# A change to a kernel

A Trainium2 kernel in raw Bass. Each change is traced through the code before it is run; then its result is given, and at the end why.

## The inputs

From the reference program:

~~~python
D_MODEL = 1024
BATCH = 1
SEQ = 1024
DEPTH = 1
DEC_BATCH = 8
DEC_SEQ = 16
PAST_LEN = 128
CHUNK = 64
MIX_WIDTH = D_MODEL
RMS_EPS = 1e-6
R_HEAD_DIM = 64
R_WIDTH = MIX_WIDTH // 2
R_HEADS = R_WIDTH // R_HEAD_DIM
R_DECAY_LORA = 64
R_AAA_LORA = 64
R_GATE_LORA = 160
P_RWKV = 3 * R_WIDTH + R_DECAY_LORA + R_AAA_LORA + R_GATE_LORA
R_SPLITS = (R_WIDTH, 2 * R_WIDTH, 3 * R_WIDTH, 3 * R_WIDTH + R_DECAY_LORA,
            3 * R_WIDTH + R_DECAY_LORA + R_AAA_LORA)
LN_X_EPS = 64e-5
L2_EPS = 1e-12
A_HEAD_DIM = 64
A_WIDTH = MIX_WIDTH - R_WIDTH
A_HEADS = A_WIDTH // A_HEAD_DIM
A_KV_HEADS = 2
A_GROUP = A_HEADS // A_KV_HEADS
A_KV_WIDTH = A_KV_HEADS * A_HEAD_DIM
A_SCALE = A_HEAD_DIM ** -0.5
WINDOW = 128
W_CHUNKS = WINDOW // CHUNK
BAND = (W_CHUNKS + 1) * CHUNK
P_TOTAL = P_RWKV + A_WIDTH + 2 * A_KV_WIDTH
PEER_HEADS = 8
PEER_QDIM = 256
PEER_HALF = PEER_QDIM // 2
N_KEYS = 128
N_EXPERTS = N_KEYS * N_KEYS
PEER_TOPK = 16
PEER_BLOCK = 256
~~~

The reference program's inputs, by name, type and shape:

~~~text
x_prompt: float32 [1, 1024, 1024]
x_sample: float32 [8, 16, 1024]
state_rwkv_shift: float32 [1, 8, 1, 1824]
state_rwkv_wkv: float32 [1, 8, 8, 64, 64]
cache_swa_k: float32 [1, 8, 128, 2, 64]
cache_swa_v: float32 [1, 8, 128, 2, 64]
norm_mix_g: float32 [1, 1024]
w_in: float32 [1, 1024, 2592]
rwkv_mu: float32 [1, 1824]
rwkv_w0: float32 [1, 512]
rwkv_w2: float32 [1, 64, 512]
rwkv_a0: float32 [1, 512]
rwkv_a2: float32 [1, 64, 512]
rwkv_g2: float32 [1, 160, 512]
rwkv_k_k: float32 [1, 512]
rwkv_k_a: float32 [1, 512]
rwkv_r_k: float32 [1, 8, 64]
rwkv_ln_w: float32 [1, 512]
rwkv_ln_b: float32 [1, 512]
attn_sinks: float32 [1, 8]
attn_out_g: float32 [1, 512]
w_out: float32 [1, 1024, 1024]
norm_ffn_g: float32 [1, 1024]
peer_w_q: float32 [1, 1024, 2048]
peer_key1: float32 [1, 128, 128]
peer_key2: float32 [1, 128, 128]
peer_down: float32 [1, 16384, 1024]
peer_up: float32 [1, 16384, 1024]
norm_final_g: float32 [1024]
~~~

## The kernel

This version passes the check below. Parts that the changes do not touch are left out, as marked.

~~~python
import math
from contextlib import ExitStack
import numpy as np
import concourse.bass as bass
from concourse import mybir
F32 = mybir.dt.float32
U32 = mybir.dt.uint32
ALU = mybir.AluOpType
ACT = mybir.ActivationFunctionType
AX = mybir.AxisListType
P = 128
D = 1024
SEQ = 1024
SAMPLES, STEPS = 8, 16
TOKENS = SEQ + SAMPLES * STEPS
TILES = TOKENS // P
PROMPT_TILES = SEQ // P
HEADS, HD = 8, 64
RW = HEADS * HD
LORA = 64
GLORA = 160
P_RWKV = 3 * RW + 2 * LORA + GLORA
Q0, K0, V0 = P_RWKV, P_RWKV + RW, P_RWKV + RW + 128
P_TOTAL = V0 + 128
KC = D // P
PAIRS = HEADS // 2
RMS_EPS = 1e-6
LN_EPS = 64e-5
L2_EPS = 1e-12
SCALE = HD ** -0.5
PGROUPS = 6
PG = P_TOTAL // PGROUPS
EXPERTS = 128 * 128
TOPK = 16
SLOTS = 8 * TOPK
MASK2, MASKN, IND, RC_COLS = 0, 256, 384, 392
TRI_X, TRI_I, TRI_S = MASK2, MASK2 + P, MASKN
DECAY = -math.exp(-0.5)
RKC, LNW, LNB, OUTG, SINK = 0, RW, 2 * RW, 3 * RW, 4 * RW
BC_COLS = 4 * RW + HEADS
NEG = -1e30
W0_ROW, A0_ROW, KK_ROW = 32, 64, 96
DVE_LINKS = 54
DVE_LINKS_SAMPLE = 63
ROUTE_LINKS = 37
END_LINKS = 4
class Signal:
    def __init__(self, ctx, nc, name, per=1, first=None):
        self.sem, self.per, self.first = ctx.enter_context(nc.semaphore(name)), per, first or per
    def due(self, t, k):
        return k if isinstance(t, int) and t == 0 else t * self.per + (self.first - self.per + k)
    def of(self, t):
        return self.first if isinstance(t, int) and t == 0 else self.per
class Link:
    def __init__(self, eng, ended, t):
        self.eng, self.ended, self.t, self.n = eng, ended, t, 0
    def __call__(self, ins):
        self.n += 1
        ins.then_inc(self.ended.sem, 1)
        self.eng.wait_ge(self.ended.sem, self.ended.due(self.t, self.n))
    def hold(self, ins, passed):
        self.n += 1
        ins.then_inc(self.ended.sem, 1)
        self.eng.wait_ge(self.ended.sem, self.ended.due(self.t, self.n)).then_inc(passed.sem, 1)
    def close(self):
        assert self.n == self.ended.of(self.t), (self.ended.sem, self.n, self.ended.of(self.t))
def row(vec):
    return vec.rearrange("(a n) -> a n", a=1)
def prepare(nc, A, C, W, spare, ps):
    with ExitStack() as ctx:
        def sb(name, shape, dt=F32):
            return ctx.enter_context(nc.sbuf_tensor("pj_" + name, shape, dt))
        def signal(name, per=1):
            return Signal(ctx, nc, name, per)
        gain = sb("gain_col", [P, KC])
        ident = C["ident"]
        x = sb("x_in", [P, 3, D])
        junk = sb("squares", [P, D])
        ssq = sb("ssq_a", [P, TILES])
        hT_s = sb("hT_s", [P, KC, P])
        pbuf = sb("proj_sb", [P, P_TOTAL])
        rstd = W["rstd"]
        hT = lambda j: W["hT"][:, j - 1, :, :] if j else hT_s[:, :, :]
        psT = ps[:, 0:2, :].rearrange("p b (k n) -> p (b k) n", n=P)
        psP = ps[:, 2:2 + PGROUPS, :]
        x_row = lambda j: (TILES - 1 if j == 0 else j - 1) * P
        const_loaded = signal("const_a_loaded")
# ... lines 88 to 94 left out
        rstd_ready = signal("rstd_ready")
        transposed = signal("transposed")
        hT_ready = signal("hT_ready")
        proj_done = signal("proj_done")
        act_evac = signal("act_evac")
        dve_evac = signal("dve_evac")
        zeroed = signal("zeroed")
        stored = signal("proj_stored")
        parts = [[(0, KC, W["w"][:, 0, :, :])], [(0, KC, W["w"][:, 1, :, :])]] + spare
        w_of = lambda g, k: next(buf[:, k - at, :] for at, n, buf in parts[g] if at <= k < at + n)
        out = A["proj"]
        w_in = A["w_in"].rearrange("(k p) n -> p k n", p=P)
        block = ctx.enter_context(nc.Block())
        @block.sync
        def _(sp):
            def load(j):
                if j >= 3:
                    sp.wait_ge(squared.sem, j - 2)
                    sp.wait_ge(transposed.sem, j - 2)
                sp.dma_start(x[:, j % 3, :], A["x"][x_row(j):x_row(j) + P, :]).then_inc(x_loaded[j % 3].sem, 16)
            load(0)
            sp.dma_start(ident[:, :], A["ident"]).then_inc(const_loaded.sem, 16)
            sp.dma_start(gain[:, :], A["norm_mix_col"]).then_inc(const_loaded.sem, 16)
            for g in range(PGROUPS):
                for at, n, buf in parts[g]:
                    sp.dma_start(buf, w_in[:, at:at + n, g * PG:(g + 1) * PG]).then_inc(w_in_loaded[g].sem, 16)
                if g < 2:
                    load(g + 1)
            for j in range(3, TILES):
                load(j)
            sp.wait_ge(zeroed.sem, 1)
            sp.dma_start(out[0:P, :], pbuf[:, :]).then_inc(stored.sem, 16)
            sp.dma_start(A["p_moved"][0:1, :], pbuf[0:1, 0:P_RWKV]).then_inc(stored.sem, 16)
            later = constant_loads(A, C)
            for dst, src in later:
                sp.dma_start(dst, src).then_inc(later_loaded.sem, 16)
            sp.wait_ge(act_evac.sem, 3)
            sp.wait_ge(dve_evac.sem, 3)
            sp.dma_start(out[P + SEQ:P + TOKENS, :], pbuf[:, :]).then_inc(stored.sem, 16)
            sp.wait_ge(later_loaded.sem, 16 * len(later))
            sp.wait_ge(later_zeroed.sem, len(constant_zeros(C)))
            sp.wait_ge(stored.sem, 48)
        @block.gpsimd
        def _(pool):
            for n, z in enumerate(constant_zeros(C)):
                pool.memset(z, 0.0).then_inc(later_zeroed.sem, 1)
                pool.wait_ge(later_zeroed.sem, n + 1)
        @block.scalar
        def _(act):
            for j in range(TILES):
                act.wait_ge(x_loaded[j % 3].sem, 16 * (j // 3 + 1))
                if j:
                    act.wait_ge(squared.sem, j)
                act.activation(junk[:, :], x[:, j % 3, :], ACT.Square,
                               accum_out=ssq[:, j:j + 1]).then_inc(squared.sem, 1)
                act.wait_ge(var_ready.sem, j + 1)
                act.activation(rstd[:, j:j + 1], ssq[:, j:j + 1], ACT.Sqrt).then_inc(std_ready.sem, 1)
            act.wait_ge(rstd_ready.sem, 1)
            act.wait_ge(stored.sem, 32)
            for g in range(0, PGROUPS, 2):
                act.wait_ge(proj_done.sem, g + 1)
                act.activation(pbuf[:, g * PG:(g + 1) * PG], psP[:, g, 0:PG], ACT.Copy,
                               scale=rstd[:, 0:1]).then_inc(act_evac.sem, 1)
        @block.vector
        def _(dve):
            dve.memset(pbuf[:, :], 0.0).then_inc(zeroed.sem, 1)
            dve.wait_ge(const_loaded.sem, 32)
            for j in range(TILES):
                dve.wait_ge(squared.sem, j + 1)
                dve.tensor_scalar(ssq[:, j:j + 1], ssq[:, j:j + 1], 1.0 / D, RMS_EPS,
                                  ALU.mult, ALU.add).then_inc(var_ready.sem, 1)
                dve.wait_ge(transposed.sem, j + 1)
                for k in range(0, KC, 4):
                    dve.tensor_tensor(hT(j)[:, k:k + 4, :], psT[:, k:k + 4, :],
                                      gain[:, k:k + 4].unsqueeze(2).to_broadcast([P, 4, P]),
                                      ALU.mult).then_inc(hT_ready.sem, 1)
                dve.wait_ge(std_ready.sem, j + 1)
                dve.reciprocal(rstd[:, j:j + 1], rstd[:, j:j + 1]).then_inc(rstd_ready.sem, 1)
            dve.wait_ge(rstd_ready.sem, TILES)
            dve.wait_ge(stored.sem, 32)
            for g in range(1, PGROUPS, 2):
                dve.wait_ge(proj_done.sem, g + 1)
                dve.tensor_scalar(pbuf[:, g * PG:(g + 1) * PG], psP[:, g, 0:PG],
                                  rstd[:, 0:1], None, ALU.mult).then_inc(dve_evac.sem, 1)
        @block.tensor
        def _(pe):
            pe.wait_ge(const_loaded.sem, 32)
            def transposes(j):
                pe.wait_ge(x_loaded[j % 3].sem, 16 * (j // 3 + 1))
                if j:
                    pe.wait_ge(hT_ready.sem, 2 * j)
                for k in range(KC):
                    last = pe.transpose(psT[:, k, :], x[:, j % 3, k * P:(k + 1) * P], ident[:, :])
                last.then_inc(transposed.sem, 1)
            transposes(0)
            transposes(1)
            for g in range(PGROUPS):
                pe.wait_ge(w_in_loaded[g].sem, 16 * len(parts[g]))
                for k in range(KC):
                    last = pe.matmul(psP[:, g, 0:PG], hT_s[:, k, :], w_of(g, k), start=k == 0, stop=k == KC - 1)
                last.then_inc(proj_done.sem, 1)
                transposes(g + 2)
            transposes(TILES - 1)
CAND = [(0, 1, 0, 4), (1, 1, 0, 2), (2, 2, 0, 1),
        (0, 1, 4, 4), (1, 1, 2, 2), (2, 2, 1, 1), (4, 4, 0, 1),
        (0, 1, 8, 8), (1, 1, 4, 4), (2, 1, 2, 3), (3, 1, 2, 2), (4, 1, 1, 2), (5, 3, 1, 1), (8, 8, 0, 1)]
NCAND = sum(n * m for _, n, _, m in CAND)
RING = 11
DIAGS = 8
VECTOR_CREDIT = 8
WRING = 6
MARKS = 71
BEGIN, LAST, END = 6, 7, MARKS + 4
STAGES = ((6, 2, 0.2), (7, 4, 0.2),
# ... lines 209 to 218 left out
ADD_LAG, PE_LAG = 1, 2
def stage_tables():
    upto, share, first, done = [0] * BEGIN, {}, BEGIN, 0
# ... lines 222 to 225 left out
        first, done = last + 1, done + slots
    vector, owed = [], 0.0
    for s in range(SLOTS):
        mark = min(next(m for m, n in enumerate(upto) if n > s) + ADD_LAG, END)
# ... lines 230 to 234 left out
SLOTS_UPTO, ON_VECTOR = stage_tables()
ON_PE = [s for s in range(SLOTS) if s not in ON_VECTOR]
class Experts:
    def __init__(self, *work, last):
        self.work, self.last, self.mark, self.done = work, last, BEGIN - 1, [0] * len(work)
    def upto(self, mark, table=SLOTS_UPTO):
        while self.mark < mark:
            self.mark += 1
            for n, (run, lag) in enumerate(self.work):
                end = table[max(0, min(self.mark - lag, len(table) - 1))]
                if end > self.done[n]:
                    run(range(self.done[n], end))
                    self.done[n] = end
    def finish(self):
        self.upto(END + PE_LAG)
        assert all(n == SLOTS for n in self.done)
        self.last()
    def alone(self):
        table = [0] * BEGIN + list(range(1, SLOTS + 1))
        self.upto(len(table) - 1 + PE_LAG, table)
        self.last()
class Turn:
    def __init__(self, ahead, experts):
        self.ahead, self.experts, self.mark = ahead, experts, 0
    def upto(self, mark):
        while self.mark < mark:
            self.mark += 1
            if self.ahead and self.mark < BEGIN:
                self.ahead.upto(MARKS + self.mark)
            if self.ahead and self.mark == BEGIN:
                self.ahead.upto(END + PE_LAG)
            if self.ahead and self.mark == LAST:
                self.ahead.finish()
            self.experts.upto(self.mark)
PROJECTIONS = PROMPT_TILES * PGROUPS
SPLITS = PROMPT_TILES * -(-P_RWKV // PG)
PROJECTION_STAGES = ((1, 1), (2, 1), (4, 0), (7, 3), (16, 6), (25, 6), (28, 3), (38, 9), (48, 4), (60, 8), (MARKS, 7))
def projection_table():
    upto, first, done = [0], 1, 0
    for last, parts in PROJECTION_STAGES:
        upto += [round(done + parts * (m - first + 1) / (last - first + 1)) for m in range(first, last + 1)]
        first, done = last + 1, done + parts
    assert done == PROJECTIONS
    return upto
PROJECTIONS_UPTO = projection_table()
class Projections:
    def __init__(self, run, lag):
        self.run, self.lag, self.done = run, lag, 0
    def upto(self, mark):
        end = max(self.done, PROJECTIONS_UPTO[max(0, mark - self.lag)])
        self.run(range(self.done, end))
        self.done = end
    def finish(self):
        self.upto(MARKS + self.lag)
class Alone:
    def upto(self, mark):
        pass
def constants(nc, ctx):
    sb = lambda name, shape: ctx.enter_context(nc.sbuf_tensor("cn_" + name, shape, F32))
# ... lines 294 to 305 left out
def constant_loads(A, C):
    loads = [(C["ident2"][:, :], A["ident2"]), (C["rc"][:, :], A["rc"][1]),
             (C["w2a2"][0:LORA, 0:RW], A["w2"]), (C["w2a2"][LORA:P, RW:], A["a2"]),
             (C["g2a"][:, :], A["g2"][0:P, :]), (C["g2b"][0:GLORA - P, :], A["g2"][P:GLORA, :]),
             (C["g2b"][W0_ROW:W0_ROW + 1, :], row(A["w0"])), (C["g2b"][A0_ROW:A0_ROW + 1, :], row(A["a0"])),
             (C["g2b"][KK_ROW:KK_ROW + 1, :], row(A["k_k"])),
             (C["keysT"][:, 0, :], A["key1T"]), (C["keysT"][:, 1, :], A["key2T"]),
             (C["iota"][:, :], row(A["iota"]).to_broadcast([P, NCAND]))]
    for name, at, n in (("r_k", RKC, RW), ("ln_w", LNW, RW), ("ln_b", LNB, RW), ("out_g", OUTG, RW),
                        ("sinks", SINK, HEADS)):
        loads.append((C["bc"][:, at:at + n], row(A[name]).to_broadcast([P, n])))
    return loads
def constant_zeros(C):
    return (C["w2a2"][0:LORA, RW:], C["w2a2"][LORA:P, 0:RW])
def mix_and_route(nc, A, C):
    with ExitStack() as ctx:
        def sb(name, shape, dt=F32):
            return ctx.enter_context(nc.sbuf_tensor("mx_" + name, shape, dt))
        def flag(name, per=1, first=None):
            return Signal(ctx, nc, name, per, first)
        ident, ident2, rc, bc, w2a2, g2a, g2b, keysT, iota, G, H = (C[n] for n in (
# ... lines 327 to 330 left out
        sa = sb("sa", [P, 2, RW])
# ... lines 332 to 336 left out
        bk = sb("bk", [P, 2, RW])
        arT = sb("arT", [P, PAIRS, 2 * P])
        bkT = sb("bkT", [P, 2, PAIRS, P])
# ... lines 340 to 342 left out
        S = sb("S", [P, PAIRS, HD])
# ... lines 344 to 348 left out
        stat = sb("stat", [P, 4])
        def part(buf, at, shape):
            names = "abcd"[:len(buf.shape) - 1]
            flat = buf[tuple([slice(None)] * len(buf.shape))]
            if len(buf.shape) > 2:
                flat = flat.rearrange(f"p {' '.join(names)} -> p ({' '.join(names)})")
            n = math.prod(shape)
            flat = flat[:, at:at + n]
            if len(shape) == 2:
                flat = flat.rearrange("p (a b) -> p a b", b=shape[1])
            if len(shape) == 3:
                flat = flat.rearrange("p (a b c) -> p a b c", b=shape[1], c=shape[2])
            return flat
# ... lines 362 to 364 left out
        X = part(p_cur, 0, (HEADS, P))
        rpT = part(p_cur, HEADS * P, (PAIRS, P))
        mu, p_kept, p_sample = part(ex, 0, (P_RWKV,)), part(ex, 0, (P_RWKV,)), part(fac, 0, (P_RWKV,))
# ... lines 368 to 385 left out
        ps = ctx.enter_context(nc.psum_tensor("mx_ps", [P, 8, 512], F32))
# ... lines 387 to 390 left out
        GB = (0, 1, 4, 5)
        consts = flag("mix_consts")
        copied = flag("copied")
        ones_ready = flag("ones_ready")
        late_consts = flag("late_consts")
        tile_end = flag("mix_tile_end", 3, 4)
        p_in = flag("p_in", 16)
        prev_in = flag("prev_in", 16)
        prev_fix = flag("prev_fix")
        prev_rest = flag("prev_rest")
        vec_in = flag("vec_in", 16, 16 * 2)
        q_in = flag("q_in", 16)
        kv_in = flag("kv_in", 16)
# ... lines 404 to 497 left out
        proj = A["proj"]
        def mix_sync(sp, t, m, src):
            sample = m["sample"]
            if not sample:
                sp.wait_ge(w_used.sem, w_used.due(t, 0))
            if sample:
                sp.dma_start(p_sample, proj[bass.ds(P + src, P), 0:P_RWKV]).then_inc(p_in.sem, 16)
                sp.dma_start(xs[STEPS:P, :], proj[bass.ds(P - 1 + src + STEPS, P - STEPS), 0:P_RWKV])\
                  .then_inc(prev_in.sem, 16)
                sp.dma_start(xs[1:STEPS, :], proj[bass.ds(P + src, STEPS - 1), 0:P_RWKV]).then_inc(prev_rest.sem, 16)
                sp.dma_start(mu, row(A["mu"]).to_broadcast([P, P_RWKV])).then_inc(vec_in.sem, 16)
            else:
                sp.dma_start(xs[:, :], A["p_moved"][bass.ds(src, P), :]).then_inc(prev_in.sem, 16)
                sp.dma_start(p_kept, A["p_kept"][bass.ds(src, P), :]).then_inc(p_in.sem, 16)
            sp.dma_start(kac, row(A["k_a"]).to_broadcast([P, RW])).then_inc(vec_in.sem, 16)
            if sample:
                sp.wait_ge(prev_in.sem, prev_in.due(t, 16))
                sp.wait_ge(prev_rest.sem, 16)
                sp.dma_start(xs[0:P:STEPS, :], A["state_shift"]).then_inc(prev_fix.sem, 16)
                for b in range(SAMPLES):
                    sp.dma_start(m["kv"][:, b, 0:P], A["cache_k"][b]).then_inc(kv_in2.sem, 16)
                    sp.dma_start(m["kv"][:, b, P:2 * P], A["cache_v"][b]).then_inc(kv_in2.sem, 16)
                sp.dma_start(m["kv"][:, SAMPLES, :], proj[bass.ds(P + src, P), K0:P_TOTAL]).then_inc(kv_in.sem, 16)
                sp.dma_start(m["amask"][:, :], A["mask_sample"]).then_inc(mask_in.sem, 16)
                for b in range(SAMPLES):
                    for o in range(2):
                        sp.dma_start(m["S"](b)[o * HD:(o + 1) * HD, :, :],
                                     A["state_wkvT"][b, o]).then_inc(s_loaded.sem, 16)
            else:
                sp.dma_start(m["kv"][:, :, :], proj[bass.ds(src, 2 * P), K0:P_TOTAL]
                             .rearrange("(n p) c -> p n c", p=P)).then_inc(kv_in.sem, 16)
                sp.dma_start(m["amask"][:, :], A["mask_prompt"][bass.ds(src, P), :]).then_inc(mask_in.sem, 16)
        def queries_sync(sp, t, src):
            sp.wait_ge(factors.sem, factors.due(t, 5))
            sp.dma_start(q_rows, proj[bass.ds(P + src, P), Q0:K0]).then_inc(q_in.sem, 16)
        def mix_scalar(act, t, m, slots):
            sample, nk, width = m["sample"], m["nk"], m["width"]
# ... lines 535 to 551 left out
            act.wait_ge(lora_out.sem, lora_out.due(t, 1))
            act.activation(sa[:, :, :], ps[:, 1:3, :], ACT.Sigmoid).then_inc(sig_ready.sem, 1)
            slots.upto(5)
            act.wait_ge(cum_done.sem, cum_done.due(t, 1))
            act.activation(ex[:, 1, :], bank(4), ACT.Exp, scale=DECAY).then_inc(exps_ready.sem, 1)
            act.activation(ex[:, 2, :], bank(5), ACT.Exp, scale=-DECAY).then_inc(exps_ready.sem, 1)
            act.activation(ex[:, 0, :], bank(5), ACT.Exp, scale=DECAY).then_inc(exps_ready.sem, 1)
# ... lines 559 to 570 left out
            for i in range(m["applied"] - 1):
# ... lines 572 to 576 left out
                if i < m["applied"] - 2:
                    ins = act.activation(pw[:, (i + 1) % 2, :, :], blocks(banks(4, 2), P), ACT.Copy)
                ins.then_inc(sq_ready.sem, 1)
            slots.upto(17)
            act.wait_ge(y0_out.sem, y0_out.due(t, 1))
            act.activation(y[:, :], bank(3), ACT.Copy).then_inc(y0_ready.sem, 1)
            for n in range(m["maps"]):
                slots.upto(18 + n)
# ... lines 585 to 595 left out
            act.activation(qT[:, :, :], blocks(bank(1), P), ACT.Copy)
            act.activation(m["keyT"], banks(m["kt_bank"], 3)[:, 0:nk * P], ACT.Copy).then_inc(qkT_ready.sem, 1)
            for h in range(HEADS):
                d = h % 2
                slots.upto(29 + h)
                act.wait_ge(max_ready.sem, max_ready.due(t, h + 1))
                act.activation(m["sc"][d], m["sc"][d], ACT.Exp, bias=ast[:, 2, h:h + 1],
                               scale=SCALE, accum_out=ast[:, 3, h:h + 1]).then_inc(pr_ready.sem, 1)
                act.wait_ge(prT_out.sem, prT_out.due(t, h + 1))
                act.activation(m["prT"][d], bank(m["prT_bank"][d])[:, 0:width],
                               ACT.Copy).then_inc(prT_ready.sem, 1)
            slots.upto(37)
            act.wait_ge(sink_in.sem, sink_in.due(t, 1))
# ... lines 609 to 612 left out
        def mix_vector(dve, t, m, slots):
            link = Link(dve, dve_link, t)
            sample, nk, width = m["sample"], m["nk"], m["width"]
            B = lambda c, n: bc[:, c:c + n]
            h3 = lambda ap: ap.rearrange("p (h c) -> p h c", c=HD)
            blocks = lambda ap, n: ap.rearrange("p (a n) -> p a n", n=n)
            per_head = lambda ap: ap.unsqueeze(2).to_broadcast([P, HEADS, HD])
            r, k, vv = (xs[:, n * RW:(n + 1) * RW] for n in range(3))
            slots.upto(1)
            dve.wait_ge(p_in.sem, p_in.due(t, 16))
            dve.wait_ge(prev_in.sem, prev_in.due(t, 16))
            dve.wait_ge(vec_in.sem, vec_in.due(t, vec_in.of(t)))
            if sample:
                dve.wait_ge(prev_fix.sem, 16)
                link(dve.tensor_tensor(xs[:, :], xs[:, :], p_sample, ALU.subtract))
                link(dve.tensor_tensor(xs[:, :], xs[:, :], mu, ALU.mult))
            dve.tensor_tensor(xs[:, :], xs[:, :], p_sample if sample else p_kept, ALU.add).then_inc(xs_ready.sem, 1)
            dve.wait_ge(xs_ready.sem, xs_ready.due(t, 1))
            dve.wait_ge(kkc_out.sem, kkc_out.due(t, 1))
# ... lines 632 to 652 left out
            dve.wait_ge(exps_ready.sem, exps_ready.due(t, 3))
            dve.tensor_tensor(fac[:, 1, :], r, ex[:, 0, :], ALU.mult).then_inc(factors.sem, 1)
            dve.tensor_tensor(fac[:, 2, :], work2, ex[:, 2, :], ALU.mult).then_inc(factors.sem, 1)
            dve.tensor_tensor(fac[:, 3, :], k2, ex[:, 2, :], ALU.mult).then_inc(factors.sem, 1)
            slots.upto(6)
            dve.wait_ge(exps_ready.sem, exps_ready.due(t, 4))
            for n, f in enumerate((work2, k2)):
                if sample:
                    link(dve.tensor_tensor(bk[:, n, :], f[:, :], ex[:, 3, :], ALU.mult))
                    dve.tensor_scalar(m["bk_odd"][:, n, :], bk[:, n, :], m["rowm"][:, 1:2], None, ALU.mult)
                    ins = dve.tensor_scalar(bk[:, n, :], bk[:, n, :], m["rowm"][:, 0:1], None, ALU.mult)
                else:
                    ins = dve.tensor_tensor(bk[:, n, :], f[:, :], ex[:, 3, :], ALU.mult)
            ins.then_inc(factors.sem, 1)
            m2 = rc[:, MASK2:MASK2 + 2 * P].unsqueeze(1).to_broadcast([P, PAIRS, 2 * P])
            at = 8
# ... lines 669 to 689 left out
            if sample:
# ... lines 691 to 693 left out
                ins = dve.tensor_tensor(rpT, rpT, cm(0), ALU.mult)
            ins.then_inc(rp_ready.sem, 1)
            def decays(n):
                dve.wait_ge(exps_ready.sem, exps_ready.due(t, 5))
                first = m["column"](n)
                step = m["column"](n + 1) - first
                of = pc[:, :, first:first + 3 * step + 1:step].rearrange("p q n -> p n q").unsqueeze(3)
                link(dve.tensor_tensor(G[:, :, :, :], of.to_broadcast([P, 4, PAIRS, HD]),
                                       ident2[:, :].unsqueeze(1).unsqueeze(1).to_broadcast([P, 4, PAIRS, HD]), ALU.mult))
            def state_map(n):
                if n >= 4:
                    b = m["column"](n)
                    link(dve.tensor_tensor(G[:, n % 4, :, :], pc[:, :, b:b + 1].to_broadcast([P, PAIRS, HD]),
                                           ident2[:, :].unsqueeze(1).to_broadcast([P, PAIRS, HD]), ALU.mult))
                dve.wait_ge(gh_out.sem, gh_out.due(t, n + 1))
                dve.tensor_tensor(G[:, n % 4, :, :], G[:, n % 4, :, :], blocks(ps[:, GB[n % 4], 0:256], HD), ALU.add)\
                   .then_inc(g_ready.sem, 1)
            def next_state(n):
                dve.wait_ge(st_out.sem, st_out.due(t, n + 1))
                dve.wait_ge(h_ready.sem, h_ready.due(t, n + 1))
                dve.tensor_tensor(m["S"](m["column"](n)), blocks(ps[:, 2, 0:256], HD), H[:, n % 4, :, :],
                                  ALU.add)\
                   .then_inc(s_ready.sem, 1)
# ... lines 717 to 815 left out
            def products(left, o, first, done):
                for q in range(PAIRS):
                    last = pe.matmul(ps[:, first + q // 2, (q % 2) * 256:(q % 2) * 256 + 256],
                                     left[half(o), q, :], arT[half(o), q, :], start=True, stop=True)
                last.then_inc(done.sem, 1)
# ... lines 821 to 892 left out
            def state_product(n):
                for q in range(PAIRS):
                    for o in range(2):
                        last = pe.matmul(ps[half(o), 2, q * HD:(q + 1) * HD], G[half(o), n % 4, q, :],
                                         m["S"](m["column"](n))[half(o), q, :],
                                         start=True, stop=True, tile_position=(o * HD, o * HD))
                last.then_inc(st_out.sem, 1)
# ... lines 900 to 986 left out
        def w_block(n):
            return A["w_out"][n * P:(n + 1) * P, :] if n < KC else A["w_q"][n - KC]
        def route_sync(sp, t, xrow):
            sp.wait_ge(y_done.sem, y_done.due(t, 1))
            if t >= 2:
                sp.wait_ge(y_stored.sem, y_stored.due(t - 2, 16))
            sp.dma_start(x2_of(t), A["x"][bass.ds(xrow, P), :]).then_inc(x_in.sem, 16)
            sp.dma_start(gain, row(A["norm_ffn"]).to_broadcast([P, D])).then_inc(gain_in.sem, 16)
            for n in range(24):
                if n >= WRING:
                    sp.wait_ge(w_used.sem, w_used.due(t, n - WRING + 1))
                sp.dma_start(wring[n % WRING], w_block(n)).then_inc(w_loaded[n % WRING].sem, 16)
# ... lines 999 to 1024 left out
            def weights(n):
                pe.wait_ge(w_loaded[n % WRING].sem, w_loaded[n % WRING].due(t, 16 * (n // WRING + 1)))
                return wring[n % WRING]
# ... lines 1028 to 1161 left out
        with ExitStack() as own:
            W = {"hT": own.enter_context(nc.sbuf_tensor("pj_hT", [P, PROMPT_TILES, KC, P], F32)),
                 "w": own.enter_context(nc.sbuf_tensor("pj_w", [P, 2, KC, PG], F32)),
                 "rstd": own.enter_context(nc.sbuf_tensor("pj_rstd", [P, TILES], F32))}
            prepare(nc, A, C, W, [[(0, 4, part(ex, 0, (4, PG))), (4, 4, part(fac, 0, (4, PG)))],
                                  [(0, 4, part(pqb, 0, (4, PG))), (4, 4, part(pqk, 0, (4, PG)))],
                                  [(0, 4, part(xs, 0, (4, PG))), (4, 4, part(acc, 0, (4, PG)))],
                                  [(2 * n, 2, part(buf, 0, (2, PG))) for n, buf in enumerate((sa, arT, bk, bkT))]], ps)
            def sb1(name, shape):
                return own.enter_context(nc.sbuf_tensor("st_" + name, shape, F32))
            NK = SAMPLES + 1
            keyT_s = sb1("keyT", [P, NK * P])
            states = sb1("states", [P, SAMPLES, PAIRS, HD])
            late = sb1("late", [P, 4, 3 * P])
# ... lines 1176 to 1192 left out
                def products(parts):
                    for i in parts:
                        g, u = divmod(i, PROMPT_TILES)
                        if g >= 2:
                            pe.wait_ge(w_next[g % 2].sem, 16 * (g // 2))
                        if i:
                            pe.wait_ge(proj_copied.sem, i)
                        for k in range(KC):
                            last = pe.matmul(ps[:, 7, 0:PG], W["hT"][:, u, k, :], W["w"][:, g % 2, k, :],
                                             start=k == 0, stop=k == KC - 1)
                        last.then_inc(proj_out.sem, 1)
                return Projections(products, 0)
            def projections_scalar(act):
                def copies(parts):
                    for i in parts:
                        g, u = divmod(i, PROMPT_TILES)
                        act.wait_ge(proj_out.sem, i + 1)
                        if i >= 3:
                            act.wait_ge(proj_stored[i % 3].sem, 16 * (i // 3))
                            act.wait_ge(split_ready.sem, 2 * min(i - 2, SPLITS))
                        act.activation(pbuf[:, i % 3, :], ps[:, 7, 0:PG], ACT.Copy,
                                       scale=W["rstd"][:, u + 1:u + 2]).then_inc(proj_copied.sem, 1)
                        act.wait_ge(proj_copied.sem, i + 1)
                        act.dma_start(proj[P + u * P:2 * P + u * P, g * PG:(g + 1) * PG], pbuf[:, i % 3, :])\
                           .then_inc(proj_stored[i % 3].sem, 16)
                        if u == PROMPT_TILES - 1 and g + 2 < PGROUPS:
                            act.dma_start(W["w"][:, g % 2, :, :], A["w_in"].rearrange("(k p) n -> p k n", p=P)
                                          [:, :, (g + 2) * PG:(g + 3) * PG]).then_inc(w_next[g % 2].sem, 16)
                return Projections(copies, 1)
            block = own.enter_context(nc.Block())
            @block.gpsimd
            def _(pool):
                for i in range(SPLITS):
                    g, u = divmod(i, PROMPT_TILES)
                    at = g * PG
                    n = min(PG, P_RWKV - at)
                    moved, kept = split[:, i % 2, 0, 0:n], split[:, i % 2, 1, 0:n]
                    if u == 0:
                        if g:
                            pool.wait_ge(split_ready.sem, 2 * i)
                        pool.dma_start(mu_part[:, 0:n], row(A["mu"])[:, at:at + n].to_broadcast([P, n])).then_inc(mu_in.sem, 16)
                        pool.wait_ge(mu_in.sem, 16 * (g + 1))
                    pool.wait_ge(proj_copied.sem, i + 1)
                    if i >= 2:
                        pool.wait_ge(split_stored[i % 2].sem, 32 * (i // 2))
                    pool.tensor_tensor(moved, pbuf[:, i % 3, 0:n], mu_part[:, 0:n], ALU.mult).then_inc(split_ready.sem, 1)
                    pool.wait_ge(split_ready.sem, 2 * i + 1)
                    pool.tensor_tensor(kept, pbuf[:, i % 3, 0:n], moved, ALU.subtract).then_inc(split_ready.sem, 1)
                    pool.wait_ge(split_ready.sem, 2 * i + 2)
                    pool.dma_start(A["p_moved"][1 + u * P:1 + u * P + P, at:at + n], moved).then_inc(split_stored[i % 2].sem, 16)
                    pool.dma_start(A["p_kept"][u * P:u * P + P, at:at + n], kept).then_inc(split_stored[i % 2].sem, 16)
                for n in range(2):
                    pool.wait_ge(split_stored[n].sem, 32 * (SPLITS // 2))
            @block.sync
            def _(sp):
                sp.dma_start(m["rowm"][:, :], A["rowm"]).then_inc(consts.sem, 16)
                sp.dma_start(m["colm"][:, :, :], A["colm"]).then_inc(consts.sem, 16)
                mix_sync(sp, 0, m, SEQ)
                copies = ((A["shift_sample"], proj[P + SEQ + STEPS - 1:P + TOKENS:STEPS, 0:P_RWKV]),
                          (A["k_sample"][:, P - STEPS:, :], proj[P + SEQ:, K0:V0].rearrange("(b s) c -> b s c", s=STEPS)),
                          (A["v_sample"][:, P - STEPS:, :], proj[P + SEQ:, V0:].rearrange("(b s) c -> b s c", s=STEPS)),
                          (A["k_sample"][:, 0:P - STEPS, :], A["cache_k"][:, STEPS:, :]),
                          (A["v_sample"][:, 0:P - STEPS, :], A["cache_v"][:, STEPS:, :]))
                for dst, src in copies:
                    sp.dma_start(dst, src).then_inc(copied.sem, 16)
                queries_sync(sp, 0, SEQ)
                sp.wait_ge(s_ready.sem, SAMPLES)
                for b in range(SAMPLES):
                    for o in range(2):
                        sp.dma_start(A["wkvT_sample"][b, o], m["S"](b)[o * HD:(o + 1) * HD, :, :])\
                          .then_inc(s_stored.sem, 16)
                route_sync(sp, 0, SEQ)
                sp.wait_ge(s_stored.sem, 32 * SAMPLES)
                sp.wait_ge(copied.sem, 16 * len(copies))
            @block.scalar
            def _(act):
                slots = projections_scalar(act)
                mix_scalar(act, 0, m, slots)
                route_scalar(act, 0, slots)
                slots.finish()
                for n in range(3):
                    act.wait_ge(proj_stored[n].sem, 16 * len(range(n, PROJECTIONS, 3)))
            @block.vector
            def _(dve):
                dve.memset(loraT[32:64, 2 * P:], 1.0)
                dve.memset(loraT[64:P, 2 * P:], 1.0).then_inc(ones_ready.sem, 1)
                dve.wait_ge(consts.sem, 32)
                mix_vector(dve, 0, m, none)
                route_vector(dve, 0, none)
            @block.tensor
            def _(pe):
                pe.wait_ge(ones_ready.sem, 1)
                slots = projections_tensor(pe)
                mix_tensor(pe, 0, m, slots)
                route_tensor(pe, 0, slots)
                slots.finish()
        with ExitStack() as own:
            def sb2(name, shape, dt=F32):
                return own.enter_context(nc.sbuf_tensor("ex_" + name, shape, dt))
# ... lines 1292 to 1304 left out
            def load_gain(sp, t):
                sp.wait_ge(tile_end.sem, tile_end.due(t, 0))
                sp.dma_start(gain_f, row(A["norm_final"]).to_broadcast([P, D])).then_inc(gain_f_in.sem, 16)
            def store_y(sp, t):
                sp.wait_ge(y_ready.sem, y_ready.due(t, 1))
                sp.dma_start(A["y"][bass.ds(t * P, P), :], x2_of(t)).then_inc(y_stored.sem, 16)
            def experts_gpsimd(pool, t):
                pool.wait_ge(handed.sem, handed.due(t, 1)).then_inc(row_free.sem, 1)
                for s in range(SLOTS):
                    g = t * SLOTS + s
                    if g >= RING:
                        u, old = divmod(g - RING, SLOTS)
                        used, on, credit = (dve_used, ON_VECTOR, VECTOR_CREDIT) if old in ON_VECTOR else (pe_used, ON_PE, DIAGS)
                        pool.wait_ge(used.sem, used.due(u, on.index(old) + 1 + credit)).then_inc(row_free.sem, 1)
                    pool.indirect_dma_start(rows[:, g % RING, :], None, A["experts"],
                                            bass.IndirectOffsetOnAxis(expert[:, t % 2, s:s + 1], 0))\
                        .then_inc(row_in[g % RING].sem, 16)
# ... lines 1322 to 1338 left out
                def last():
                    act.wait_ge(ssq2_ready.sem, ssq2_ready.due(t, 1))
                    act.activation(stat[:, 3:4], stat[:, 3:4], ACT.Sqrt).then_inc(std2_ready.sem, 1)
# ... lines 1342 to 1359 left out
                def dots(slots):
                    for s in slots:
                        g = t * SLOTS + s
                        r = g % RING
                        dve.wait_ge(row_in[r].sem, 16 * (g // RING + 1))
                        dve.tensor_tensor_reduce(out=down[:, r, :], in0=down[:, r, :], in1=tn[:, :],
                                                 scale=1.0, scalar=0.0, op0=ALU.mult, op1=ALU.add,
                                                 accum_out=coef[:, s:s + 1]).then_inc(dotted.sem, 1)
                def add(slots):
                    for s in slots:
                        if s in ON_VECTOR:
                            n, r = ON_VECTOR.index(s), (t * SLOTS + s) % RING
                            dve.wait_ge(coefs.sem, coefs.due(t, s + 1))
                            dve.wait_ge(dve_used.sem, dve_used.due(t, n + VECTOR_CREDIT))
                            dve.scalar_tensor_tensor(out=x2[:, :], in0=up[:, r, :], scalar=coef[:, s:s + 1],
                                                     in1=x2[:, :], op0=ALU.mult, op1=ALU.add)\
                               .then_inc(dve_used.sem, 1)
# ... lines 1377 to 1394 left out
            T = PROMPT_TILES
            @block.sync
            def _(sp):
                sp.dma_start(rc[:, :], A["rc"][0]).then_inc(late_consts.sem, 16)
                sp.wait_ge(late_consts.sem, 16)
                sp.sem_inc(tile_end.sem, 1)
                copies = ((A["shift_prompt"], proj[P + SEQ - 1:P + SEQ, 0:P_RWKV]),
                          (A["k_prompt"], proj[SEQ:P + SEQ, K0:V0]),
                          (A["v_prompt"], proj[SEQ:P + SEQ, V0:P_TOTAL]))
                for t in range(T):
                    mix_sync(sp, t + 1, m, t * P)
                    for dst, src in copies if t == 0 else ():
                        sp.dma_start(dst, src).then_inc(copied.sem, 16)
                    if t:
                        load_gain(sp, t + 1)
                        store_y(sp, t - 1)
                    queries_sync(sp, t + 1, t * P)
                    route_sync(sp, t + 1, t * P)
                load_gain(sp, T + 1)
                store_y(sp, T - 1)
                store_y(sp, T)
                for o in range(2):
                    sp.dma_start(A["wkvT_prompt"][o], S[o * HD:(o + 1) * HD, :, :])\
                      .then_inc(s_stored.sem, 16)
                sp.wait_ge(y_stored.sem, 16 * (T + 1))
                sp.wait_ge(s_stored.sem, 32 * (SAMPLES + 1))
                sp.wait_ge(copied.sem, 16 * 8)
            @block.gpsimd
            def _(pool):
                for t in range(T + 1):
                    experts_gpsimd(pool, t)
            @block.scalar
            def _(act):
                act.sem_inc(tile_end.sem, 1)
                ahead = None
                for t in range(T):
                    experts = experts_scalar(act, t)
                    slots = Turn(ahead, experts)
                    mix_scalar(act, t + 1, m, slots)
                    route_scalar(act, t + 1, slots)
                    act.sem_inc(tile_end.sem, 1)
                    slots.upto(MARKS)
                    ahead = experts
                ahead.finish()
                experts_scalar(act, T).alone()
            @block.vector
            def _(dve):
                dve.memset(S[:, :, :], 0.0)
                dve.sem_inc(dve_used.sem, VECTOR_CREDIT)
                dve.sem_inc(tile_end.sem, 1)
                ahead = None
                for t in range(T):
                    experts = experts_vector(dve, t)
                    slots = Turn(ahead, experts)
                    dve.wait_ge(tile_end.sem, tile_end.due(t + 1, 0))
                    mix_vector(dve, t + 1, m, slots)
                    route_vector(dve, t + 1, slots)
                    dve.sem_inc(tile_end.sem, 1)
                    slots.upto(MARKS)
                    ahead = experts
                ahead.finish()
                experts_vector(dve, T).alone()
            @block.tensor
            def _(pe):
                pe.sem_inc(pe_used.sem, DIAGS)
                pe.sem_inc(tile_end.sem, 1)
                ahead = None
                for t in range(T):
                    experts = experts_tensor(pe, t)
                    slots = Turn(ahead, experts)
                    mix_tensor(pe, t + 1, m, slots)
                    route_tensor(pe, t + 1, slots)
                    pe.wait_ge(sco_out.sem, sco_out.due(t + 1, 4))
                    pe.sem_inc(tile_end.sem, 1)
                    slots.upto(MARKS)
                    ahead = experts
                ahead.finish()
                experts_tensor(pe, T).alone()
def build(nc, A):
    A["proj"] = nc.dram_tensor("proj_rows", (P + TOKENS, P_TOTAL), F32, kind="Internal").ap()
    A["p_moved"] = nc.dram_tensor("moved_rows", (1 + SEQ, P_RWKV), F32, kind="Internal").ap()
    A["p_kept"] = nc.dram_tensor("kept_rows", (SEQ, P_RWKV), F32, kind="Internal").ap()
    with ExitStack() as ctx:
        C = constants(nc, ctx)
        mix_and_route(nc, A, C)
# ... lines 1480 to 1505 left out
OUTPUTS = {
# ... lines 1507 to 1510 left out
def kernel(**inputs):
# ... lines 1512 to 1537 left out
    A = {name: nc.dram_tensor(name, x.shape, F32, kind="ExternalInput").ap() for name, x in arrays.items()}
    A.update({name: nc.dram_tensor(name, shape, F32, kind="ExternalOutput").ap() for name, shape in OUTPUTS.items()})
# ... lines 1540 to 1549 left out
~~~

## The check

Each version is built for the chip and then run in the instruction-level simulator with its race detector on. The run must end, and the outputs must be finite and agree with the reference within bounds. A version can fail by a data race, a semaphore race, a deadlock, NaN or inf, wrong values, a read of memory that it has not written, or a refusal by the build. The simulator fills memory that was never written with NaN and refuses most reads of bytes that still belong to an earlier tile. The race detector takes semaphore waits and drains, with what follows from them, as order. Queue order serves between TensorE's matmuls and transposes, except in the row-tile case below; on another engine it does not order a compute instruction's write after an earlier compute instruction's read, whatever the distance. It also counts as data races, when nothing orders them, two engines on one PSUM bank and 32-partition quadrant, reads included; two matmuls from different row tiles of one tiling mode into one bank and quadrant; and two Pool instructions in which different Q7 cores both read or both write the same 16 partitions, the cores being counted from each operand's start partition. A wait on an engine's compute instruction covers its earlier compute instructions. Most reads of SBUF or PSUM bytes last written under another tensor's name are refused, padding included.

## Change 1, to the kernel above

~~~diff
--- before.py
+++ after.py
@@ -29,6 +29,7 @@
 L2_EPS = 1e-12
 SCALE = HD ** -0.5
 PGROUPS = 6
+SPLIT_GROUP = 3
 PG = P_TOTAL // PGROUPS
 EXPERTS = 128 * 128
 TOPK = 16
@@ -66,7 +67,7 @@
         assert self.n == self.ended.of(self.t), (self.ended.sem, self.n, self.ended.of(self.t))
 def row(vec):
     return vec.rearrange("(a n) -> a n", a=1)
-def prepare(nc, A, C, W, spare, ps):
+def prepare(nc, A, C, W, spare, p_sample, ps):
     with ExitStack() as ctx:
         def sb(name, shape, dt=F32):
             return ctx.enter_context(nc.sbuf_tensor("pj_" + name, shape, dt))
@@ -78,7 +79,8 @@
         junk = sb("squares", [P, D])
         ssq = sb("ssq_a", [P, TILES])
         hT_s = sb("hT_s", [P, KC, P])
-        pbuf = sb("proj_sb", [P, P_TOTAL])
+        pbuf = sb("proj_sb", [P, P_TOTAL - P_RWKV])
+        zeros = sb("zeros", [P, P_RWKV])
         rstd = W["rstd"]
         hT = lambda j: W["hT"][:, j - 1, :, :] if j else hT_s[:, :, :]
         psT = ps[:, 0:2, :].rearrange("p b (k n) -> p (b k) n", n=P)
@@ -104,6 +106,12 @@
         w_of = lambda g, k: next(buf[:, k - at, :] for at, n, buf in parts[g] if at <= k < at + n)
         out = A["proj"]
         w_in = A["w_in"].rearrange("(k p) n -> p k n", p=P)
+        def evacuations(g, odd):
+            if g >= PGROUPS or g % 2 != odd:
+                return []
+            n = max(0, min(PG, P_RWKV - g * PG))
+            return ([(p_sample[:, g * PG:g * PG + n], 0, g, n)] if n else []) + (
+                [(pbuf[:, g * PG + n - P_RWKV:(g + 1) * PG - P_RWKV], n, g, PG - n)] if n < PG else [])
         block = ctx.enter_context(nc.Block())
         @block.sync
         def _(sp):
@@ -118,22 +126,22 @@
             for g in range(PGROUPS):
                 for at, n, buf in parts[g]:
                     sp.dma_start(buf, w_in[:, at:at + n, g * PG:(g + 1) * PG]).then_inc(w_in_loaded[g].sem, 16)
-                if g < 2:
-                    load(g + 1)
-            for j in range(3, TILES):
+                load(g + 1)
+            for j in range(PGROUPS + 1, TILES):
                 load(j)
             sp.wait_ge(zeroed.sem, 1)
-            sp.dma_start(out[0:P, :], pbuf[:, :]).then_inc(stored.sem, 16)
-            sp.dma_start(A["p_moved"][0:1, :], pbuf[0:1, 0:P_RWKV]).then_inc(stored.sem, 16)
+            sp.dma_start(out[0:P, K0:], zeros[:, 0:P_TOTAL - K0]).then_inc(stored.sem, 16)
+            sp.dma_start(A["p_moved"][0:1, :], zeros[0:1, :]).then_inc(stored.sem, 16)
             later = constant_loads(A, C)
             for dst, src in later:
                 sp.dma_start(dst, src).then_inc(later_loaded.sem, 16)
             sp.wait_ge(act_evac.sem, 3)
             sp.wait_ge(dve_evac.sem, 3)
-            sp.dma_start(out[P + SEQ:P + TOKENS, :], pbuf[:, :]).then_inc(stored.sem, 16)
+            sp.dma_start(out[P + SEQ:P + TOKENS, 0:P_RWKV], p_sample).then_inc(stored.sem, 16)
+            sp.dma_start(out[P + SEQ:P + TOKENS, P_RWKV:], pbuf[:, :]).then_inc(stored.sem, 16)
             sp.wait_ge(later_loaded.sem, 16 * len(later))
             sp.wait_ge(later_zeroed.sem, len(constant_zeros(C)))
-            sp.wait_ge(stored.sem, 48)
+            sp.wait_ge(stored.sem, 64)
         @block.gpsimd
         def _(pool):
             for n, z in enumerate(constant_zeros(C)):
@@ -149,15 +157,18 @@
                                accum_out=ssq[:, j:j + 1]).then_inc(squared.sem, 1)
                 act.wait_ge(var_ready.sem, j + 1)
                 act.activation(rstd[:, j:j + 1], ssq[:, j:j + 1], ACT.Sqrt).then_inc(std_ready.sem, 1)
-            act.wait_ge(rstd_ready.sem, 1)
-            act.wait_ge(stored.sem, 32)
-            for g in range(0, PGROUPS, 2):
-                act.wait_ge(proj_done.sem, g + 1)
-                act.activation(pbuf[:, g * PG:(g + 1) * PG], psP[:, g, 0:PG], ACT.Copy,
-                               scale=rstd[:, 0:1]).then_inc(act_evac.sem, 1)
+                if j == 2:
+                    act.wait_ge(rstd_ready.sem, 1)
+                    act.wait_ge(proj_done.sem, SPLIT_GROUP)
+                if j >= 2:
+                    for out, at, g, n in evacuations(j - 2, 0):
+                        act.wait_ge(proj_done.sem, max(g + 1, SPLIT_GROUP))
+                        ins = act.activation(out, psP[:, g, at:at + n], ACT.Copy, scale=rstd[:, 0:1])
+                    if evacuations(j - 2, 0):
+                        ins.then_inc(act_evac.sem, 1)
         @block.vector
         def _(dve):
-            dve.memset(pbuf[:, :], 0.0).then_inc(zeroed.sem, 1)
+            dve.memset(zeros[:, :], 0.0).then_inc(zeroed.sem, 1)
             dve.wait_ge(const_loaded.sem, 32)
             for j in range(TILES):
                 dve.wait_ge(squared.sem, j + 1)
@@ -170,12 +181,14 @@
                                       ALU.mult).then_inc(hT_ready.sem, 1)
                 dve.wait_ge(std_ready.sem, j + 1)
                 dve.reciprocal(rstd[:, j:j + 1], rstd[:, j:j + 1]).then_inc(rstd_ready.sem, 1)
-            dve.wait_ge(rstd_ready.sem, TILES)
-            dve.wait_ge(stored.sem, 32)
-            for g in range(1, PGROUPS, 2):
-                dve.wait_ge(proj_done.sem, g + 1)
-                dve.tensor_scalar(pbuf[:, g * PG:(g + 1) * PG], psP[:, g, 0:PG],
-                                  rstd[:, 0:1], None, ALU.mult).then_inc(dve_evac.sem, 1)
+                if j == 2:
+                    dve.wait_ge(rstd_ready.sem, 1)
+                if j >= 2:
+                    for out, at, g, n in evacuations(j - 2, 1):
+                        dve.wait_ge(proj_done.sem, max(g + 1, SPLIT_GROUP))
+                        ins = dve.tensor_scalar(out, psP[:, g, at:at + n], rstd[:, 0:1], None, ALU.mult)
+                    if evacuations(j - 2, 1):
+                        ins.then_inc(dve_evac.sem, 1)
         @block.tensor
         def _(pe):
             pe.wait_ge(const_loaded.sem, 32)
@@ -268,7 +281,7 @@
             self.experts.upto(self.mark)
 PROJECTIONS = PROMPT_TILES * PGROUPS
 SPLITS = PROMPT_TILES * -(-P_RWKV // PG)
-PROJECTION_STAGES = ((1, 1), (2, 1), (4, 0), (7, 3), (16, 6), (25, 6), (28, 3), (38, 9), (48, 4), (60, 8), (MARKS, 7))
+PROJECTION_STAGES = ((1, 3), (2, 1), (4, 0), (7, 3), (16, 6), (25, 6), (28, 3), (38, 9), (48, 4), (60, 8), (MARKS, 5))
 def projection_table():
     upto, first, done = [0], 1, 0
     for last, parts in PROJECTION_STAGES:
@@ -281,7 +294,7 @@
     def __init__(self, run, lag):
         self.run, self.lag, self.done = run, lag, 0
     def upto(self, mark):
-        end = max(self.done, PROJECTIONS_UPTO[max(0, mark - self.lag)])
+        end = max(self.done, PROJECTIONS_UPTO[max(min(mark, 1), mark - self.lag)])
         self.run(range(self.done, end))
         self.done = end
     def finish(self):
@@ -394,7 +407,7 @@
         ones_ready = flag("ones_ready")
         late_consts = flag("late_consts")
         tile_end = flag("mix_tile_end", 3, 4)
-        p_in = flag("p_in", 16)
+        p_in = flag("p_in", 16, 0)
         prev_in = flag("prev_in", 16)
         prev_fix = flag("prev_fix")
         prev_rest = flag("prev_rest")
@@ -501,7 +514,6 @@
             if not sample:
                 sp.wait_ge(w_used.sem, w_used.due(t, 0))
             if sample:
-                sp.dma_start(p_sample, proj[bass.ds(P + src, P), 0:P_RWKV]).then_inc(p_in.sem, 16)
                 sp.dma_start(xs[STEPS:P, :], proj[bass.ds(P - 1 + src + STEPS, P - STEPS), 0:P_RWKV])\
                   .then_inc(prev_in.sem, 16)
                 sp.dma_start(xs[1:STEPS, :], proj[bass.ds(P + src, STEPS - 1), 0:P_RWKV]).then_inc(prev_rest.sem, 16)
@@ -619,7 +631,8 @@
             per_head = lambda ap: ap.unsqueeze(2).to_broadcast([P, HEADS, HD])
             r, k, vv = (xs[:, n * RW:(n + 1) * RW] for n in range(3))
             slots.upto(1)
-            dve.wait_ge(p_in.sem, p_in.due(t, 16))
+            if not sample:
+                dve.wait_ge(p_in.sem, p_in.due(t, 16))
             dve.wait_ge(prev_in.sem, prev_in.due(t, 16))
             dve.wait_ge(vec_in.sem, vec_in.due(t, vec_in.of(t)))
             if sample:
@@ -656,6 +669,8 @@
             dve.tensor_tensor(fac[:, 3, :], k2, ex[:, 2, :], ALU.mult).then_inc(factors.sem, 1)
             slots.upto(6)
             dve.wait_ge(exps_ready.sem, exps_ready.due(t, 4))
+            if sample:
+                dve.wait_ge(consts.sem, 32)
             for n, f in enumerate((work2, k2)):
                 if sample:
                     link(dve.tensor_tensor(bk[:, n, :], f[:, :], ex[:, 3, :], ALU.mult))
@@ -1166,7 +1181,7 @@
             prepare(nc, A, C, W, [[(0, 4, part(ex, 0, (4, PG))), (4, 4, part(fac, 0, (4, PG)))],
                                   [(0, 4, part(pqb, 0, (4, PG))), (4, 4, part(pqk, 0, (4, PG)))],
                                   [(0, 4, part(xs, 0, (4, PG))), (4, 4, part(acc, 0, (4, PG)))],
-                                  [(2 * n, 2, part(buf, 0, (2, PG))) for n, buf in enumerate((sa, arT, bk, bkT))]], ps)
+                                  [(2 * n, 2, part(buf, 0, (2, PG))) for n, buf in enumerate((sa, arT, bk, bkT))]], p_sample, ps)
             def sb1(name, shape):
                 return own.enter_context(nc.sbuf_tensor("st_" + name, shape, F32))
             NK = SAMPLES + 1
@@ -1245,9 +1260,9 @@
                     pool.wait_ge(split_stored[n].sem, 32 * (SPLITS // 2))
             @block.sync
             def _(sp):
+                mix_sync(sp, 0, m, SEQ)
                 sp.dma_start(m["rowm"][:, :], A["rowm"]).then_inc(consts.sem, 16)
                 sp.dma_start(m["colm"][:, :, :], A["colm"]).then_inc(consts.sem, 16)
-                mix_sync(sp, 0, m, SEQ)
                 copies = ((A["shift_sample"], proj[P + SEQ + STEPS - 1:P + TOKENS:STEPS, 0:P_RWKV]),
                           (A["k_sample"][:, P - STEPS:, :], proj[P + SEQ:, K0:V0].rearrange("(b s) c -> b s c", s=STEPS)),
                           (A["v_sample"][:, P - STEPS:, :], proj[P + SEQ:, V0:].rearrange("(b s) c -> b s c", s=STEPS)),
@@ -1276,7 +1291,6 @@
             def _(dve):
                 dve.memset(loraT[32:64, 2 * P:], 1.0)
                 dve.memset(loraT[64:P, 2 * P:], 1.0).then_inc(ones_ready.sem, 1)
-                dve.wait_ge(consts.sem, 32)
                 mix_vector(dve, 0, m, none)
                 route_vector(dve, 0, none)
             @block.tensor
~~~

### Trace

1. The diff, hunk by hunk.
 - Adds `SPLIT_GROUP = 3`; `prepare` takes `p_sample`.
 - `pbuf` shrinks to 768 columns; `zeros` [P, 1824] is new.
 - `evacuations(g, odd)` maps PSUM banks 2..7 to `p_sample` or `pbuf`.
 - SP loads `load(g + 1)` in every group, then tiles 7 and 8; zero stores come from `zeros`; sample rows go out in two stores; final `stored` is 64.
 - ACT and DVE evacuate inside the tile loop; the waits on `stored` 32 and on `rstd_ready` TILES go.
 - `PROJECTION_STAGES` starts with (1, 3) and ends with 5; `Projections.upto` indexes `max(min(mark, 1), mark - lag)`.
 - `p_in = flag("p_in", 16, 0)`; the sample load and wait of `p_in` go.
 - `consts` is waited for later in `mix_vector`, and its loads follow `mix_sync`.

2. Shapes. P_RWKV = 1536+128+160 = 1824, K0 = 2336, P_TOTAL = 2592, PG = 432. Groups 0..3 give n = 432, into `p_sample` columns 0..1727. Group 4 gives n = 96: `p_sample[:, 1728:1824]`, then `pbuf[:, 0:336]` from PSUM column 96. Group 5 gives n = 0: `pbuf[:, 336:768]`. Every column is covered once. 768 + 1824 = 2592, so the space is unchanged.

3. Does writing `p_sample` destroy weights? It is a view of `fac`, whose first 1728 columns hold group 2's k = 4..7. Each evacuation waits for `max(g + 1, SPLIT_GROUP)`, at least 3, on `proj_done`; that increment sits on group 2's last matmul, and PE starts and completes matmuls in order. Closed, and the view keeps `fac`'s own name.

4. PSUM: group g is bank 2 + g, 1728 bytes. ACT reads even groups and DVE odd ones, after `proj_done` g + 1, while PE is in later banks or in `psT` banks 0 and 1. No two engines share a bank.

5. Can the interleaving lock up `prepare`? PE order is t0, t1, g0, t2, g1, t3, g2, t4, g3, t5, g4, t6, g5, t7, t8. ACT at j = 2 waits for `proj_done` 3, having raised `squared` to 3. PE's t3 needs `load(3)` (squared 1, transposed 1) and `hT_ready` 6, which DVE gives from tiles 0..2 and `squared` 3. Group 2's weights are issued before `load(3)`. This proceeds.

6. Middle trip: ACT at j = 6 waits for `proj_done` 5. PE's t5 needs `load(5)` (squared 3) and `hT_ready` 10, which needs `squared` 5; ACT has given 7. Last: DVE at j = 7 waits for 6. PE's t6 needs `load(6)` (squared 4, transposed 4) and `hT_ready` 12, already given by tiles 0..5. Group 5's weights follow `load(5)`. `prepare` ends; `act_evac` and `dve_evac` each reach 3.

7. rstd column 0: both engines wait for `rstd_ready` 1, the first reciprocal. Later square roots write other columns. The removed wait for TILES leaves the last reciprocal and tile 8's `hT` to the end of the block. The passing code starts the third block with a bare `pe.sem_inc(tile_end.sem, 1)` and new `ex_` tensors over freed space, which points to a closing drain and barrier. The printed lines do not show the block's exit, so a small doubt stays.

8. Stores: four on `stored`, 64 in all, and no partial wait remains. Rows 0..127 of `proj` are now written only from K0. The readers of those rows are `kv` loads at `proj[bass.ds(src, 2 * P), K0:P_TOTAL]`; queries start at row P. `p_moved` row 0 still gets zeros. No unwritten DRAM is read.

9. Sample reads: DVE reads `p_sample` after the block in which SP waited for both evacuations and for `stored` 64. The bytes are written before `xs` subtracts them. `rowm` is used after the new `consts` wait; lines 632 to 652 are left out and not guessed at.

10. Projection stages: 3+1+0+3+6+6+3+9+4+8+5 = 48, so the assertion holds. At mark 1 ACT runs i = 0..2. PE's i = 1 needs `proj_copied` 1, which ACT gives at mark 1; ACT's copies below i = 3 wait only for `proj_out`. The lines around `slots.upto(1)` on ACT, and PE's first calls, are left out.

11. The counts of `p_in`. The intention looks like first = 0, so that `due(1, 16)` is 16 + (0 - 16 + 16) = 16. Does the class give that? `self.first` is set by `first or per`. With `first` = 0, which is falsy, the result is `per`, so `self.first` = 16.

12. Then `due(t, k)` for t = 1 is 1 * 16 + (16 - 16 + 16) = 32. For the sample tile t = 0 there is now neither increment nor wait, so the semaphore enters the third block at 0. `mix_sync(sp, 1, m, 0)` adds 16 with the `p_kept` load. DVE waits at `p_in.due(t, 16)`, that is for 32, and sees 16.

13. Can a later increment rescue it? The next comes from `mix_sync(sp, 2, ...)`. Before that SP must pass `queries_sync(sp, 1, 0)`, which waits for `factors.due(1, 5)`. The increments of `factors` printed in `mix_vector` come after DVE's `p_in` wait, so tile 1's cannot fire. `route_sync` also waits for `y_done`, and tile 2's `mix_sync` for `w_used.due(2, 0)`. SP waits for DVE and DVE for SP. No other printed line increments `p_in`.

14. Other users of `due` are untouched: `vec_in` has first 32 and `tile_end` first 4, both truthy. Only the zero falls through `or`.

15. Weighing: the `p_in` shortfall of 16 is met on every schedule, at the first prompt tile. The ordering at the first block's end is only a possible fault and rests on an unseen exit. The run is expected to get through `prepare` and the sample tile and then stop, with DVE waiting for 32 on `p_in` and SP stuck on `factors`.

Verdict before the run: it deadlocks (chance of passing: 3 in 100).

### Result

The version deadlocked.

~~~text
DeadlockException: Deadlock detected!
simulate(): machine quiescent with 54 timeline(s) still parked — deadlock:
  core 0 I-16016: parked on SemWait { wait: SyncWait { sync_type: semaphore, id: 105, ant_name: Some("p_in"), wait_mode: sem_ge_imm, wait_value: Some(32), wait_reg: None }, receive_overhead_ns: 11 }
  core 0 I-23205: parked on SemWait { wait: SyncWait { sync_type: semaphore, id: 115, ant_name: Some("lora_in"), wait_mode: sem_ge_imm, wait_value: Some(2), wait_reg: None }, receive_overhead_ns: 29 }
[cut]
~~~

## Trying a fix

Steps 11 to 13 found this. The parked wait on p_in for 32 is step 12's wait; lora_in at 2 likely starves behind it, and the message is cut. A repair must let Signal keep a zero first; mending the class leaves flag("p_in", 16, 0) meaningful.

~~~diff
--- before.py
+++ after.py
@@ -48,5 +48,5 @@
 class Signal:
     def __init__(self, ctx, nc, name, per=1, first=None):
-        self.sem, self.per, self.first = ctx.enter_context(nc.semaphore(name)), per, first or per
+        self.sem, self.per, self.first = ctx.enter_context(nc.semaphore(name)), per, per if first is None else first
     def due(self, t, k):
         return k if isinstance(t, int) and t == 0 else t * self.per + (self.first - self.per + k)
~~~

With first = 0, p_in.due(1, 16) is 16 and p_in.due(2, 16) is 32, matching one load per prompt tile; omitted arguments still fall back to per. No buffer or instruction is added. The risks are a left-out flag that also passes zero, and a data race in the reordered blocks that the deadlock hid. Both look small: the printed store, PSUM and projection counts agree. Chance of passing: 85 in 100.

The patched version passed the check.

The run confirms the count and shows no second fault in the simulator; the patched version was not run on a chip. The patch cures the fault, adds no order and gives up nothing of the change. "A repair must let Signal keep a zero first" is too strong: with the class as it was, waiting for `p_in.due(t, 0)` also gives 16 and 32 (not run). The `lora_in` remark is a guess and stays unproven.

## Why change 1 failed

The rule is Python's: `or` takes its right side for any falsy left side, so `first or per` cannot tell an explicit zero from a missing argument. Before the change the default was right, because the sample tile's `p_sample` load raised the semaphore by the same amount as every later tile's load.

A chip would be harmed too: the Trainium skill's page on debugging hangs names unsatisfiable semaphore waits as a usual cause of kernel hangs. The failing version was not run on a chip.

The trace in hindsight. Steps 11 to 13 decided it, and they hold.

Step 7 inferred a drain at the block's exit from neighbouring code. The patched version keeps those lines and passed in the simulator, which settles that doubt for the checker alone. Step 9 left out part of `mix_vector`, and step 10 the code around `slots.upto(1)`; both are settled in the same limited way. Step 13's claim about the `factors` increments covers printed lines only.

To carry over. When a change alters how much a tile raises a semaphore, recompute every later `due` value through the class code. Where an argument may be 0, check whether it survives a default written with `or`, as in `first or per`.
